# A change to a kernel

A Trainium2 kernel in raw Bass. Each change is traced through the code before it is run; then its result is given, and at the end why.

## The inputs

From the reference program:

~~~python
D_MODEL = 2048
BATCH = 1
SEQ = 512
DEPTH = 1
PLE_DIM = 256
D_FF = 4 * D_MODEL
MIX_WIDTH = D_MODEL
HG_WIDTH = MIX_WIDTH // 2
HG_HEAD_DIM = 128
HG_HEADS = HG_WIDTH // HG_HEAD_DIM
GLA_WIDTH = MIX_WIDTH - HG_WIDTH
GLA_HEADS = 4
GLA_DV = GLA_WIDTH // GLA_HEADS
GLA_DK = GLA_DV // 2
GLA_KEY_WIDTH = GLA_HEADS * GLA_DK
GLA_GATE_RANK = 16
GLA_GATE_NORM = 16.0
CONV_WIDTH = 4
CHUNK = 64
EPS = 1e-6
SPLIT_POINTS = (
    HG_WIDTH,
    2 * HG_WIDTH,
    3 * HG_WIDTH,
    4 * HG_WIDTH,
    4 * HG_WIDTH + GLA_KEY_WIDTH,
    4 * HG_WIDTH + 2 * GLA_KEY_WIDTH,
    4 * HG_WIDTH + 2 * GLA_KEY_WIDTH + GLA_WIDTH,
    4 * HG_WIDTH + 2 * GLA_KEY_WIDTH + 2 * GLA_WIDTH,
)
IN_WIDTH = 4 * HG_WIDTH + 2 * GLA_KEY_WIDTH + 2 * GLA_WIDTH + GLA_GATE_RANK
CONV_CH = 2 * GLA_KEY_WIDTH + GLA_WIDTH
kernel_name = "hgrn2_gla_parallel_hybrid"
_drawn_inputs = setup_inputs
def setup_inputs(seed: int = 0) -> dict:
    key = jax.random.key(seed)
    ks = jax.random.split(key, 24)
    f32 = jnp.float32
    def nrm(k, shape, scale):
        return jax.random.normal(k, shape, f32) * scale
    def gain(k, shape):
        return 1.0 + 0.02 * jax.random.normal(k, shape, f32)
    return {
        "x": nrm(ks[0], (BATCH, SEQ, D_MODEL), 1.0),
        "p": nrm(ks[1], (DEPTH, BATCH, SEQ, PLE_DIM), 1.0),
        "g_mix": gain(ks[2], (DEPTH, D_MODEL)),
        "w_in": nrm(ks[3], (DEPTH, D_MODEL, IN_WIDTH), D_MODEL ** -0.5),
        "lb_logits": nrm(ks[4], (DEPTH, HG_WIDTH), 1.0),
        "g_hg_norm": gain(ks[5], (DEPTH, HG_WIDTH)),
        "conv_w": nrm(ks[6], (DEPTH, CONV_WIDTH, CONV_CH), CONV_WIDTH ** -0.5),
        "w_gla_gate": nrm(ks[7], (DEPTH, GLA_GATE_RANK, GLA_KEY_WIDTH), GLA_GATE_RANK ** -0.5),
        "b_gla_gate": nrm(ks[8], (DEPTH, GLA_KEY_WIDTH), 0.1),
        "g_gla_norm": gain(ks[9], (DEPTH, GLA_WIDTH)),
        "w_out": nrm(ks[10], (DEPTH, MIX_WIDTH, D_MODEL), MIX_WIDTH ** -0.5),
        "g_mlp": gain(ks[11], (DEPTH, D_MODEL)),
        "w_up": nrm(ks[12], (DEPTH, D_MODEL, D_FF), D_MODEL ** -0.5),
        "w_down": nrm(ks[13], (DEPTH, D_FF, D_MODEL), D_FF ** -0.5),
        "g_ple": gain(ks[14], (DEPTH, D_MODEL)),
        "w_pg": nrm(ks[15], (DEPTH, D_MODEL, D_MODEL), D_MODEL ** -0.5),
        "w_pp": nrm(ks[16], (DEPTH, PLE_DIM, D_MODEL), PLE_DIM ** -0.5),
        "g_final": gain(ks[17], (D_MODEL,)),
    }
def setup_inputs(seed=0):
    import zlib
    import numpy as np
    out = dict(_drawn_inputs(seed))
    spreads = {}
    factors = {'g_mix': 2.698,
     'g_hg_norm': 88.39,
     'w_gla_gate': 4.88,
     'b_gla_gate': 41.476,
     'g_gla_norm': 93.001,
     'g_mlp': 11.916,
     'g_ple': 200.0,
     'g_final': 22.337,
     'p': 8.0,
     'w_pg': 8.0,
     'w_pp': 8.0}
    for name, (base, spread) in spreads.items():
        noise = np.random.default_rng([zlib.crc32(name.encode()), seed]).standard_normal(out[name].shape)
        drawn = base * np.exp(spread * noise) if base else spread * noise
        out[name] = __import__('jax').numpy.asarray(drawn.astype(out[name].dtype))
    for name, factor in factors.items():
        out[name] = (out[name] * factor).astype(out[name].dtype)
    return out
~~~

## The kernel

This version passes the check below. Parts that the changes do not touch are left out, as marked.

~~~python
import math
from contextlib import ExitStack
import concourse.bass as bass
from concourse import mybir
F32 = mybir.dt.float32
F32R = mybir.dt.float32r
BF16 = mybir.dt.bfloat16
U8 = mybir.dt.uint8
ALU = mybir.AluOpType
ACT = mybir.ActivationFunctionType
ds = bass.ds
P = 128
S = 512
# ... lines 14 to 82 left out
class Head:
    def __init__(self, kind, h):
        self.gla = kind == "gla"
        self.h = h
        self.H = HG_HEADS + h if self.gla else h
# ... lines 88 to 104 left out
        self.slot = first % 2
        self.turn = first // 2 + per // 2 * i
    def next(self):
        return Unit(self.first + 1, self.per, self.i)
def build(nc, x, p, g_mix, w_in, lb_logits, g_hg_norm, conv_w, w_gla_gate, b_gla_gate, g_gla_norm,
          w_out, g_mlp, w_up, w_down, g_ple, w_pg, w_pp, g_final, out):
    x_tok = x[0].rearrange("(t q) d -> q t d", q=P)
    p_tok = p[0, 0].rearrange("(t q) d -> q t d", q=P)
    out_tok = out[0].rearrange("(t q) d -> q t d", q=P)
    w_in_k = w_in[0].rearrange("(k q) n -> q k n", q=P)
    w_out_k = w_out[0].rearrange("(k q) n -> q k n", q=P)
    w_up_k = w_up[0].rearrange("(k q) n -> q k n", q=P)
    w_down_k = w_down[0].rearrange("(k q) n -> q k n", q=P)
    w_pg_k = w_pg[0].rearrange("(k q) n -> q k n", q=P)
    w_pp_k = w_pp[0].rearrange("(k q) n -> q k n", q=P)
    h_dram = nc.dram_tensor("h_scratch", (4, P, 4, S), F32, kind="Internal").ap()
    forms_dram = nc.dram_tensor("forms_scratch", (CHUNKS, 2 * PRODUCTS, P, PAIRS, HALF), F32, kind="Internal").ap()
    ctx = ExitStack()
    with ctx:
        def sb(name, shape, dt=F32, stack=None):
            return (stack or ctx).enter_context(nc.sbuf_tensor(name, shape, dt))
        def sem(name):
            return ctx.enter_context(nc.semaphore(name))
        def tile(t, i):
            return t[:, ds(i, 1), :].rearrange("q o s -> q (o s)")
        region0 = -(-nc.sbuf_base // 64) * 64
        u_hi = sb("u_hi", [P, KT, S], F32R)
        u_lo = sb("u_lo", [P, KT, S], F32R)
        w_raw = sb("w_raw", [P, 2, D])
# ... lines 134 to 140 stand in the diff
        lb_r = sb("lb_r", [P, HG_HEADS])
        lb = sb("lb", [P, HG_HEADS])
        minus_one_plus_lb = sb("minus_one_plus_lb", [P, HG_HEADS])
        one_col = sb("one_col", [P, 1])
        ln_scale_col = sb("ln_scale_col", [P, 1])
        ln_shift_col = sb("ln_shift_col", [P, 1])
        x_sum = sb("x_sum", [P, NT * NT])
        x_rs = sb("x_rs", [P, 3, NT])
        rs_u = sb("rs_u", [P, S])
        reg1, reg2 = ExitStack(), ExitStack()
        region1 = nc.sbuf_base
        y = sb("y", [P, KT, S], stack=reg1)
        inverse = y[:, KT - 2, :]
        code = y[:, KT - 1, :]
        w_gate = y[:, KT - 3, :]
        x_in = y[:, :, :].rearrange("q (t c) s -> q t (c s)", t=NT)
        def mx(name, shape, dt=F32):
            return sb(name, shape, dt, reg2)
        zf = mx("zf", [P, S])
        zq = mx("zq", [P, S])
        zv = mx("zv", [P, 2, S])
        kk = mx("kk", [P, S])
        b = mx("b", [P, S])
        tmp = mx("tmp", [P, 3, S])
        kl = mx("kl", [P, 4, 256])
        kk_back = mx("kk_back", [P, NT // 2, P])
        kd_back = mx("kd_back", [P, P])
        zv_back = mx("zv_back", [P, 2, NT // 2, P])
        ql = mx("ql", [P, 4, 256])
        conv_in = mx("conv_in", [P, CONV - 1 + S])
        masks = mx("masks", [P, LEVELS, 256], U8)
        mask_diag = mx("mask_diag", [P, S], U8)
# ... lines 173 to 178 stand in the diff
        decay01 = mx("decay01", [P, 1])
        w_gate_h = mx("w_gate_h", [P, P])
        x_square = zg[:, 0, :]
        x_rs_diag = norm[:, 2, :]
        rows1 = norm[:, 0, 0:P]
        rows2 = norm[:, 1, 0:P]
        mask_f = V[:, 0:2, :].rearrange("q a c -> q (a c)")
        reg2.close()
# ... lines 187 to 192 stand in the diff
        ring = at("ring", region1 + 4 * D, [P, 3, D])
        sums = at("sums", region2 + 11 * D, [P, 4, HALF])
        stage = at("stage", region2 + 4 * D, [P, PRODUCTS, 2, HALF], F32R)
        tok = at("tok", region2 + 13 * D, [P, 3, NT])
        rs_neg = at("rs_neg", region2 + 13 * D + 64, [P, NT])
        rs_mlp = at("rs_mlp", region2 + 13 * D + 128, [P, 2, NT])
        forms = at("forms", region0, [P, PRODUCTS, 2, 4 * HALF], F32R)
        xs = at("xs", region0, [P, 2, 4, 2, 2, 2, HALF], F32R)
        xd = at("xd", region1, [P, 2, KT // 2, 2, HALF], F32R)
        x11 = at("x11", region1 + KT * D, [P, KT // 2, 2, HALF], F32R)
        raw2 = at("raw2", region1 + KT * D + 8 * D, [P, 2, D])
        tsum = at("tsum", region2 + 4 * D, [P, 4, 4, HALF])
        up_s3 = at("up_s3", region2 + 11 * D, [P, KT // 2, P])
        minus_a = rs_u[:, 0:HALF]
        x1 = at("x1", region1, [P, 4, S], F32R)
        x2 = at("x2", region2, [P, 12, S], F32R)
        x3 = at("x3", region0, [P, 16, S], F32R)
        out_row0 = at("out_row0", region1, [P, D])
        out_rows = at("out_rows", region2, [P, 3, D])
        gate_e = at("gate_e", region0 + 16 * D, [P, NT, S])
        gate_inv = at("gate_inv", region0 + 20 * D, [P, 2, S])
        pp = at("pp", region0 + 22 * D, [P, NT, S])
        g_out = at("g_out", region0 + 26 * D, [P, D])
        squares = at("squares", region0 + 30 * D, [P, S])
        p_in = at("p_in", region0 + 32 * D, [P, NT, PLE])
        pp_raw = at("pp_raw", region0 + 34 * D, [P, 2, S])
        p_hi = at("p_hi", region0 + 36 * D, [P, 2, S], F32R)
        p_lo = at("p_lo", region0 + 38 * D, [P, 2, S], F32R)
        bank = [ctx.enter_context(nc.psum_tensor(f"bank{i}", [P, S], F32)) for i in range(8)]
# ... lines 222 to 226 left out
        pp_landed, g_landed, form_stored = sem("pp_landed"), sem("g_landed"), sem("form_stored")
        x_landed = [sem(f"x_landed{c}") for c in range(NT)]
        h_landed = sem("h_landed")
        out_stored = sem("out_stored")
        raw_landed = [sem("raw_landed0"), sem("raw_landed1")]
        mix_landed = sem("mix_landed")
        first_landed = [sem(f"first_landed{j}") for j in range(PARTS - 1)]
        first_hi, first_lo = sem("first_hi"), sem("first_lo")
        pool_step, vec_ps, vec_ready, lb_step, lb_exp = (
            sem("pool_step"), sem("vec_ps"), sem("vec_ready"), sem("lb_step"), sem("lb_exp"))
        w_hi_ready, w_lo_ready = sem("w_hi_ready"), sem("w_lo_ready")
        z_done, z_evac = sem("z_done"), sem("z_evac")
        u_hi_ready, u_lo_ready = sem("u_hi_ready"), sem("u_lo_ready")
        y_lo_ready = sem("y_lo_ready")
        u_read = sem("u_read")
        xT_ps = sem("xT_ps")
        x_squared, x_stat_step, x_stat_act = sem("x_squared"), sem("x_stat_step"), sem("x_stat_act")
        diag_ready, last_squared = sem("diag_ready"), sem("last_squared")
        stat_ps = sem("stat_ps")
        decay_act, decay_step = sem("decay_act"), sem("decay_step")
        b_ready = sem("b_ready")
        sig_step, sig_act = sem("sig_step"), sem("sig_act")
        gate_zeroed, alpha_w, alpha_ps, conv_step = (
            sem("gate_zeroed"), sem("alpha_w"), sem("alpha_ps"), sem("conv_step"))
        kk_turned = sem("kk_turned")
        diff_ready, exp_ready, level_ready = sem("diff_ready"), sem("exp_ready"), sem("level_ready")
        diag_done, scores_done, cross_done, vT_done = (
            sem("diag_done"), sem("scores_done"), sem("cross_done"), sem("vT_done"))
# ... lines 255 to 260 stand in the diff
        y_step, y_ready = sem("y_step"), sem("y_ready")
        a_ready, sum_step, form_hi, form_lo = sem("a_ready"), sem("sum_step"), sem("form_hi"), sem("form_lo")
        h_turned, x_raw, x_step, xs_sum = sem("h_turned"), sem("x_raw"), sem("x_step"), sem("xs_sum")
        x22_hi, x22_ready = sem("x22_hi"), sem("x22_ready")
        xd_hi, xd_ready, xs_hi, xs_ready = sem("xd_hi"), sem("xd_ready"), sem("xs_hi"), sem("xs_ready")
        h_saved = [sem(f"h_saved{i}") for i in range(3)]
        h_back = [sem(f"h_back{b}") for b in range(4)]
        up_landed = [[sem(f"up_landed{i}{u}") for u in range(2)] for i in range(2)]
        up_hi_ready, up_lo_ready, up_sum, up_done = (
            sem("up_hi_ready"), sem("up_lo_ready"), sem("up_sum"), sem("up_done"))
        up_copied, up_added, up_relu = sem("up_copied"), sem("up_added"), sem("up_relu")
        out_done, out_added, mix_squared = sem("out_done"), sem("out_added"), sem("mix_squared")
        mlp_step, mlp_act = sem("mlp_step"), sem("mlp_act")
        half_hi, half_lo, half_done, first_done, added = (
            sem("half_hi"), sem("half_lo"), sem("half_done"), sem("first_done"), sem("added"))
        w_sum, t3_ready = sem("w_sum"), sem("t3_ready")
        xg_turned, xg_hi, xg_lo = sem("xg_turned"), sem("xg_hi"), sem("xg_lo")
        h_squared, rs_step, rs_act = sem("h_squared"), sem("rs_step"), sem("rs_act")
        gate_done, exp_done, inv_act, gate_step, pp_placed = (
            sem("gate_done"), sem("exp_done"), sem("inv_act"), sem("gate_step"), sem("pp_placed"))
        out_squared, gained = sem("out_squared"), sem("gained")
        last_gained = sem("last_gained")
        tok_step, tok_act, tok_scaled, tok_scaled_act = (
            sem("tok_step"), sem("tok_act"), sem("tok_scaled"), sem("tok_scaled_act"))
        def right(t, lv):
            return t.rearrange("q (n c) -> q n c", c=2 << lv)[:, :, 1 << lv:2 << lv]
        def left(t, lv):
            return t.rearrange("q (n c) -> q n c", c=2 << lv)[:, :, 0:1 << lv]
        def halves(t, lv):
# ... lines 290 to 598 left out
        def _(pool):
# ... lines 600 to 603 left out
            pool.memset(ones[:], 1.0).then_inc(pool_step, 1)
# ... lines 605 to 669 left out
        def _(act):
            load_mix(act)
            act.preload_act_table_set("natural_log_exp_and_others")
            def split_hi(unit, done):
# ... lines 674 to 676 left out
                act.activation(w_hi[:, unit.slot, :], w_raw[:, unit.slot, :], ACT.Copy).then_inc(w_hi_ready, 1)
# ... lines 678 to 695 left out
            def forget_gate(hd):
                n = hd.before(5, 3)
                act.wait_ge(sig_step, SIG_V * hd.sigmoid("key") + 1)
                act.activation(tmp[:, 2, :], tmp[:, 0, :], ACT.Exp, scale=-1.0).then_inc(decay_act, 1)
                inverse_1_plus_exp(hd.sigmoid("key"), 1.0, tmp[:, 0, :])
                soft_part(n + 1)
                act.activation(tmp[:, 2, :], tmp[:, 2, :], ACT.Ln, bias=one_col[:, :],
                               scale=lb[:, ds(hd.h, 1)]).then_inc(decay_act, 1)
# ... lines 704 to 710 left out
            def level_exps(hd, levels):
                for lv in levels:
                    d = tmp[:, lv % 2, :]
                    act.wait_ge(diff_ready, LEVELS * hd.H + lv + 1)
                    act.activation(left(d, lv), left(d, lv), ACT.Exp, scale=-1.0)
                    act.activation(right(d, lv), right(d, lv), ACT.Exp).then_inc(exp_ready, 1)
            def cross_exps(hd):
                act.wait_ge(decay01_ready, hd.H + 1)
                kd, qd = tmp[:, 2, :], tmp[:, 0, :]
                for t in range(3):
                    act.activation(row(kd, t), row(b, t), ACT.Exp, scale=-1.0, bias=b[:, t * P + P - 1:t * P + P])
                act.activation(row(kd, 3), row(b, 0), ACT.Exp, scale=-1.0, bias=decay01[:, :])
                act.activation(qd[:, 0:2 * P], b[:, P:3 * P], ACT.Exp)
                act.activation(row(qd, 2), row(b, 3), ACT.Exp, bias=b[:, 3 * P - 1:3 * P])
                act.activation(row(qd, 3), row(b, 3), ACT.Exp).then_inc(cross_exp, 1)
            def place_cross(hd):
                act.wait_ge(cross_done, hd.H + 1)
                act.wait_ge(level_placed, LEVELS * (hd.H + 1))
                act.wait_ge(o_done, hd.H)
                act.activation(A[:, P:2 * P], bank[6][:, 2 * P:3 * P], ACT.Copy)
                act.activation(A[:, 9 * P:10 * P], bank[6][:, 3 * P:4 * P], ACT.Copy)
                act.activation(A[:, 2 * P:4 * P], bank[7][:, 0:2 * P], ACT.Copy)
                act.activation(A[:, 5 * P:7 * P], bank[7][:, 2 * P:4 * P], ACT.Copy).then_inc(cross_placed, 1)
            def place_values(hd):
                act.wait_ge(vT_done, hd.H + 1)
                for v in range(hd.vt):
                    last = act.activation(V[:, :, v * P:(v + 1) * P],
                                          bank[2 + v][:, :].rearrange("q (t c) -> q t c", c=P), ACT.Copy)
                last.then_inc(v_placed, 1)
            def output_gates(hd, between=None):
                for v in range(hd.vt):
                    silu(hd, "gate", v)
                    if v == 0 and between:
                        between()
            def square_o(hd):
                act.wait_ge(o_done, hd.H + 1)
                act.wait_ge(y_ready, hd.H)
# ... lines 748 to 753 stand in the diff
                def slot(j):
                    split_hi(hd.unit(j + 1), hd.unit(j).u)
                if prev:
                    slot(0)
                    place_cross(prev)
                    place_values(prev)
                    output_gates(prev, (lambda: alpha(hd)) if hd.gla else None)
# ... lines 761 to 770 stand in the diff
                    slot(2)
                if prev:
                    head_norm(prev)
                if hd.gla:
                    silu(hd, "conv", 1)
                    slot(3)
                level_exps(hd, range(EARLY + 1))
                slot(hd.late - 1)
                if hd.gla:
                    silu(hd, "conv", 2)
                if early_y:
                    early_y()
                if hd.gla:
                    silu(hd, "conv", 3)
                level_exps(hd, range(EARLY + 1, LEVELS - 1))
                if hd.gla:
                    slot(5)
                if next_y:
                    next_y()
                level_exps(hd, range(LEVELS - 1, LEVELS))
                cross_exps(hd)
            def part_hi(u, j):
                if u == 0 and j < PARTS - 1:
                    act.wait_ge(first_landed[j], 16)
                else:
                    act.wait_ge(raw_landed[u], 16)
                act.activation(w_hi[:, u, part_cols(j)], w_raw[:, u, part_cols(j)], ACT.Copy)\
                    .then_inc(first_hi if j < PARTS - 1 else w_hi_ready, 1)
            def square_x(n):
# ... lines 800 to 830 left out
            def split_y(tiles):
                for k in tiles:
                    act.activation(u_hi[:, k, :], y[:, k, :], ACT.Copy).then_inc(u_hi_ready, 1)
# ... lines 834 to 870 left out
            def x_direct_hi(i):
# ... lines 872 to 876 left out
                act.activation(form_up(0, i, 0), r11x, ACT.Copy).then_inc(xd_hi, 1)
                act.wait_ge(x_raw, 2 * i + 2)
                act.activation(form_up(1, i, 0), r21x, ACT.Copy).then_inc(xd_hi, 1)
            def x_last_hi(i):
                act.activation(form_up(6, i, 0), blocks_of_x(i)[3], ACT.Copy).then_inc(x22_hi, 1)
            def x_sums_hi(i):
                act.wait_ge(xs_sum, i + 1)
                act.wait_ge(z_done, U_OUT + 12 + i // 2 + 1)
                act.activation(x_sum_form(i, 0), x_sum_of(i), ACT.Copy).then_inc(xs_hi, 1)
            def up_hi(s):
# ... lines 887 to 897 left out
                act.activation(by_tile(hi_half(s)), source_up(p, j), ACT.Copy).then_inc(up_hi_ready, 1)
# ... lines 899 to 940 left out
            def forms_hi(p, sums_too=True):
# ... lines 942 to 945 left out
                act.activation(stage[:, FORM_A11, 0, :], a[0][:, 0:HALF], ACT.Copy).then_inc(form_hi, 1)
                act.activation(stage[:, FORM_A12:FORM_A12 + 2, 0, :], a[1].rearrange("q (r s) -> q r s", r=2), ACT.Copy)\
                    .then_inc(form_hi, 1)
                act.wait_ge(sum_step, 3 * p + 3)
                act.activation(stage[:, FORM_SUMS:, 0, :], sums[:, :, :], ACT.Copy).then_inc(form_hi, 1)
            def copy_up(p, dst, bk, sign, kind=ACT.Copy):
# ... lines 952 to 993 left out
            def down_hi(G, l):
# ... lines 995 to 1013 left out
                act.activation(hi_half(s), part(half_of(G, l), i), ACT.Copy).then_inc(half_hi, 1)
# ... lines 1015 to 1063 left out
            def gate_hi(r, pos):
# ... lines 1065 to 1073 left out
                act.activation(hi_half(s), src, ACT.Copy).then_inc(half_hi, 1)
# ... lines 1075 to 1102 left out
            def place_pp(q, t):
# ... lines 1104 to 1106 left out
                act.activation(pp[:, t, :], bank[4 * (q % 2) + t][:, :], ACT.Copy).then_inc(pp_placed, 1)
# ... lines 1108 to 1132 left out
            for r, (q, tiles) in enumerate(ROUNDS):
                for pos in range(GATE_HUS):
# ... lines 1135 to 1140 left out
                    if r == 0:
# ... lines 1142 to 1146 left out
                        if pos == 5:
                            for f in range(2):
                                act.wait_ge(xg_turned, KT + f + 1)
                                act.activation(p_hi[:, f, :], bank[2 + f][:, :], ACT.Copy).then_inc(xg_hi, 1)
# ... lines 1151 to 1158 left out
                    if r == LAST and pos == 6:
# ... lines 1160 to 1162 left out
                        act.activation(by_row(out_row(1)), h[:, :, P:2 * P], ACT.Copy,
# ... lines 1164 to 1172 left out
            act.activation(by_row(out_row(2)), h[:, :, 2 * P:3 * P], ACT.Copy, scale=tok[:, 1, 2:3])\
# ... lines 1174 to 1178 left out
            act.activation(by_row(out_row(3)[:, 0:D // 2]), h[:, 0:KT // 2, 3 * P:S], ACT.Copy, scale=tok[:, 1, 3:4])\
                .then_inc(tok_scaled_act, 1)
        @block.vector
        def _(v):
            def split_lo(unit):
                v.wait_ge(w_hi_ready, unit.u + 1)
                if isinstance(unit.u, int) and unit.u == U_CODE:
                    hi = w_hi[:, unit.slot, :].rearrange("q (k c) -> q k c", c=P)
                    raw = w_raw[:, unit.slot, :].rearrange("q (k c) -> q k c", c=P)
                    v.tensor_tensor(hi[:, :, P - 2 * RANK:P - RANK], raw[:, :, P - RANK:P],
                                    hi[:, :, P - RANK:P].bitcast(F32), ALU.subtract).then_inc(w_lo_ready, 1)
                    return
                v.tensor_tensor(w_lo[:, unit.slot, :], w_raw[:, unit.slot, :],
                                w_hi[:, unit.slot, :].bitcast(F32), ALU.subtract).then_inc(w_lo_ready, 1)
# ... lines 1193 to 1206 left out
            norm_bufs = [norm[:, i, :] for i in range(3)]
            def refine_inverse(n):
# ... lines 1209 to 1212 left out
                v.scalar_tensor_tensor(out=inverse, in0=ez[:], scalar=2.0, in1=inverse, op0=ALU.subtract,
# ... lines 1214 to 1240 left out
            def forget_gate(hd, between=None):
                v.wait_ge(z_evac, hd.unit(0).u + 1)
                v.wait_ge(cross_done, hd.H)
                v.wait_ge(sig_step, SIG_V * hd.sigmoid("key"))
                v.tensor_scalar(tmp[:, 0, :], zf[:], -LN_MAX, EXP_MAX, ALU.max, ALU.min).then_inc(sig_step, 1)
                if between:
                    between()
                n = hd.sigmoid("key")
                refine_inverse(n)
                v.tensor_scalar(back(kk_back[:, :, :]), tiles_of(inverse, 1), minus_one_plus_lb[:, ds(hd.h, 1)], None, ALU.mult)
                v.tensor_scalar(kk[:], inverse, minus_one_plus_lb[:, ds(hd.h, 1)], None, ALU.mult)\
                    .then_inc(sig_step, 1)
                v.wait_ge(decay_act, hd.before(5, 3) + 5)
                v.scalar_tensor_tensor(out=zf[:], in0=zf[:], scalar=0.0, in1=tmp[:, 1, :],
                                       op0=ALU.min, op1=ALU.subtract).then_inc(decay_step, 1)
                v.wait_ge(decay_step, 2 * hd.h + 1)
                v.tensor_tensor(zf[:], zf[:], tmp[:, 2, :], ALU.add).then_inc(decay_step, 1)
                v.wait_ge(decay_step, 2 * hd.h + 2)
                v.tensor_tensor_scan(b[:], scan_mask[:], zf[:], 0.0, ALU.mult, ALU.add).then_inc(b_ready, 1)
# ... lines 1260 to 1263 left out
            def alpha_out(hd):
                v.wait_ge(decay_act, hd.before(5, 3) + 3)
                v.scalar_tensor_tensor(out=zf[:], in0=zf[:], scalar=0.0, in1=tmp[:, 1, :],
                                       op0=ALU.min, op1=ALU.subtract).then_inc(decay_step, 1)
                v.wait_ge(decay_step, hd.before(2, 3) + 2)
                v.tensor_scalar(zf[:], zf[:], 1.0 / GATE_NORM, None, ALU.mult).then_inc(decay_step, 1)
                v.wait_ge(decay_step, hd.before(2, 3) + 3)
                v.tensor_tensor_scan(b[:], scan_mask[:], zf[:], 0.0, ALU.mult, ALU.add).then_inc(b_ready, 1)
                difference(hd, 0)
                difference(hd, 1)
            def conv(hd, i, dst, ct):
                n = (4 * hd.h + i) * 4
                tap = lambda j: vec1[:, ds(ct + V_CONV + 16 * j, 1)]
                v.wait_ge(z_evac, hd.unit((0, 1, 2, 3)[i]).u + 1)
                v.tensor_scalar(dst, conv_in[:, CONV - 1:CONV - 1 + S], tap(CONV - 1), None, ALU.mult)\
                    .then_inc(conv_step, 1)
                for j in range(CONV - 1):
                    v.wait_ge(conv_step, n + j + 1)
                    v.scalar_tensor_tensor(out=dst, in0=conv_in[:, j:j + S], scalar=tap(j), in1=dst,
                                           op0=ALU.mult, op1=ALU.add).then_inc(conv_step, 1)
                v.wait_ge(conv_step, n + CONV)
                clamp(hd, "conv", i, dst)
            def difference(hd, lv):
                L = LEVELS * hd.H
                if lv == 0:
                    v.wait_ge(b_ready, hd.H + 1)
                    v.wait_ge(level_ready, L)
                    v.wait_ge(cross_done, hd.H)
                if lv >= 2:
                    v.wait_ge(level_ready, L + lv - 1)
                bv = b[:, :].rearrange("q (n c) -> q n c", c=2 << lv)
                ref = bv[:, :, (1 << lv) - 1:1 << lv].to_broadcast([P, S // (2 << lv), 2 << lv])
                v.tensor_tensor(tmp[:, lv % 2, :].rearrange("q (n c) -> q n c", c=2 << lv), bv, ref,
                                ALU.subtract).then_inc(diff_ready, 1)
# ... lines 1298 to 1303 stand in the diff
                    d = tmp[:, lv % 2, :]
                    v.wait_ge(exp_ready, L + 1)
                    if lv >= 4:
                        v.wait_ge(scores_done, L - 3)
                    for odd in range(2):
                        v.tensor_tensor(packed(kl[:, lv % 4, :], lv, odd), left_of_tiles(kk[:, :], lv, odd),
                                        left_of_tiles(d, lv, odd), ALU.mult)
                    v.tensor_tensor(halves(ql[:, lv % 4, :], lv), right(zq[:, :], lv), right(d, lv), ALU.mult)\
                        .then_inc(level_ready, 1)
                    if lv + 2 < LEVELS:
                        difference(hd, lv + 2)
            def cross_decay(hd):
                v.wait_ge(b_ready, hd.H + 1)
                v.wait_ge(level_ready, LEVELS * (hd.H + 1))
                v.tensor_tensor(decay01[:], b[:, P - 1:P], b[:, 2 * P - 1:2 * P], ALU.add)\
                    .then_inc(decay01_ready, 1)
            def cross_products(hd):
                v.wait_ge(cross_exp, hd.H + 1)
                kd, qd = tmp[:, 2, :], tmp[:, 0, :]
                v.tensor_tensor(tiles_of(kd, 0)[:, 0:2, :], tiles_of(kd, 0)[:, 0:2, :], tiles_of(kk[:, :], 0)[:, 0:2, :],
                                ALU.mult)
                v.tensor_tensor(kd_back[:, ::-1], row(kd, 1), row(kk, 1), ALU.mult)
                v.tensor_tensor(row(kd, 3), row(kd, 3), row(kk, 0), ALU.mult)
                v.tensor_tensor(qd[:, 0:2 * P], qd[:, 0:2 * P], zq[:, P:3 * P], ALU.mult)
                q3 = zq[:, 3 * P:4 * P].rearrange("q (o c) -> q o c", o=1).to_broadcast([P, 2, P])
                qd3 = qd[:, 2 * P:4 * P].rearrange("q (o c) -> q o c", o=2)
                v.tensor_tensor(qd3, qd3, q3, ALU.mult).then_inc(cross_ready, 1)
            def counted(value):
                if not isinstance(value, int):
                    v.compute_val(value)
                return value
            def place_levels(hd, levels):
                for lv in levels:
                    bk, at = LEVEL_AT[lv]
                    shape = dict(i=NT, c=1 << lv)
                    scores = counted(LEVELS * hd.H + {0: 2, 2: 3}.get(lv, LEVELS))
                    cross = counted(hd.H + 1)
                    placed = counted(LEVELS * hd.H + lv)
# ... lines 1342 to 1352 left out
            def place_early(hd):
                diag, used = counted(hd.H + 1), counted(hd.H)
# ... lines 1355 to 1369 left out
            def head_mean(hd):
                v.wait_ge(norm_ps, hd.H + 1)
                mean_square(norm_bufs, bank[3][:, :], hd.vt * P, norm_step)
            def head_output(hd):
                refine(norm_bufs, norm[:, 1, :], norm_step, 5 * hd.H + 1, norm_act, 2 * hd.H + 2)
                v.wait_ge(norm_step, 5 * hd.H + 5)
                v.wait_ge(sig_step, SIG_V * (hd.sigmoid("gate", hd.vt - 1) + 1))
                for j in range(hd.vt):
                    n = hd.before(1, 3) + 2 * j
                    if j:
                        v.wait_ge(y_step, n)
                    gain = vec2[:, ds(hd.h * 2 + (W_GLA + j), 1)] if hd.gla else vec2[:, ds(hd.h + W_HG, 1)]
                    v.scalar_tensor_tensor(out=norm[:, 2, :], in0=bank[2 + 2 * j][:, :], scalar=gain,
                                           in1=norm[:, 1, :], op0=ALU.mult, op1=ALU.mult).then_inc(y_step, 1)
                    v.wait_ge(y_step, n + 1)
                    done = y_ready if j == hd.vt - 1 else y_step
                    v.tensor_tensor(tile(y, hd.h * 2 + (HG_HEADS + j) if hd.gla else hd.h), norm[:, 2, :],
                                    zg[:, j, :], ALU.mult).then_inc(done, 1)
            def iteration(hd, prev, early_y=None, next_y=None):
                def slot(j):
                    split_lo(hd.unit(j + 1))
                if prev:
                    slot(0)
                    place_levels(prev, range(EARLY, LEVELS))
                    if not hd.gla:
                        output_gate(prev)
                    elif prev.gla:
                        output_gate(prev, {0: lambda: alpha_in(hd), 1: lambda: alpha_out(hd)})
                    else:
                        output_gate(prev, {0: lambda: alpha_in(hd)}, {0: lambda: alpha_out(hd)})
                if prev is None:
                    slot(1)
                    v.wait_ge(stat_ps, 1)
                    v.tensor_copy(rs_u[:], bank[2][:, :]).then_inc(x_stat_step, 1)
                    v.wait_ge(x_stat_step, 8)
                evacuate(hd.unit(0), conv_in[:, CONV - 1:] if hd.gla else zf[:])
                if prev:
                    slot(1)
                if hd.gla:
# ... lines 1409 to 1418 stand in the diff
                else:
                    def query():
                        evacuate(hd.unit(1), zq[:])
                        slot(2)
                    forget_gate(hd, query)
                    difference(hd, 0)
                    difference(hd, 1)
                if prev:
                    slot(2)
                    head_mean(prev)
                if hd.gla:
                    conv(hd, 1, zq[:], hd.h)
                if prev:
                    head_output(prev)
                if hd.gla:
                    apply_silu(hd, "conv", 1, zq[:], float(P) ** -0.5)
                    evacuate(hd.unit(2), conv_in[:, CONV - 1:])
                    slot(3)
                v.wait_ge(sig_step, SIG_V * (hd.operands() + 1))
                if not hd.gla:
                    v.wait_ge(z_evac, hd.unit(1).u + 1)
                if prev is None:
                    v.wait_ge(pool_step, POOL_STEPS)
                level_products(hd, range(2 if hd.gla else EARLY + 1))
                if hd.gla:
                    conv(hd, 2, zv[:, 0, :], hd.h * 2 + 8)
                    level_products(hd, range(2, EARLY + 1))
                    evacuate(hd.unit(3), conv_in[:, CONV - 1:])
                    slot(4)
                    apply_values(hd, 0)
                else:
                    evacuate_values(hd.unit(2), None if prev else FIRST_BANK)
# ... lines 1451 to 1472 left out
            def part_lo(u, j):
# ... lines 1474 to 1478 left out
                v.tensor_tensor(w_lo[:, u, part_cols(j)], w_raw[:, u, part_cols(j)],
                                w_hi[:, u, part_cols(j)].bitcast(F32), ALU.subtract)\
# ... lines 1481 to 1484 left out
            for k in range(KT):
# ... lines 1486 to 1488 left out
                v.scalar_tensor_tensor(out=u_lo[:, k, :], in0=bank[2 + k % 6][:, :],
                                       scalar=vec1[:, V_MIX + k:V_MIX + k + 1],
                                       in1=u_hi[:, k, :].bitcast(F32), op0=ALU.mult,
                                       op1=ALU.subtract).then_inc(u_lo_ready, 1)
                if k == 6:
# ... lines 1494 to 1498 left out
                    v.tensor_tensor(lb_e[:], logit, logit, ALU.subtract).then_inc(lb_step, 1)
                if k == 11:
# ... lines 1501 to 1505 left out
                    v.tensor_tensor(lb[:], lb_e[:], lb_e[:], ALU.subtract).then_inc(lb_step, 1)
# ... lines 1507 to 1532 left out
            def split_y(tiles):
                for k in tiles:
                    v.wait_ge(u_hi_ready, KT + k + 1)
                    v.tensor_tensor(u_lo[:, k, :], y[:, k, :], u_hi[:, k, :].bitcast(F32), ALU.subtract)\
# ... lines 1537 to 1569 left out
            def x_direct_lo(i):
                r11x, r12x, r21x, r22x = blocks_of_x(i)
                v.wait_ge(xd_hi, 2 * i + 1)
                v.tensor_tensor(form_up(0, i, 1), r11x, form_up(0, i, 0).bitcast(F32), ALU.subtract)
                v.wait_ge(xd_hi, 2 * i + 2)
                v.tensor_tensor(form_up(1, i, 1), r21x, form_up(1, i, 0).bitcast(F32), ALU.subtract).then_inc(xd_ready, 1)
            def x_last_lo(i):
                v.wait_ge(x22_hi, i + 1)
                v.tensor_tensor(form_up(6, i, 1), blocks_of_x(i)[3], form_up(6, i, 0).bitcast(F32), ALU.subtract)\
                    .then_inc(x22_ready, 1)
            def x_sums_lo(i):
                v.wait_ge(xs_hi, i + 1)
                v.tensor_tensor(x_sum_form(i, 1), x_sum_of(i), x_sum_form(i, 0).bitcast(F32), ALU.subtract)\
                    .then_inc(xs_ready, 1)
            def up_lo(s):
                p, j = s // PRODUCTS, s % PRODUCTS
                v.wait_ge(up_hi_ready, s + 1)
                v.tensor_tensor(by_tile(lo_half(s)), source_up(p, j), by_tile(hi_half(s).bitcast(F32)), ALU.subtract)                    .then_inc(up_lo_ready, 1)
            def up_sum_3(p):
# ... lines 1589 to 1596 left out
                v.tensor_tensor(up_s3[:, :, :], block_up(p, 0, 0), block_up(p, 1, 0), ALU.subtract).then_inc(up_sum, 1)
            def up_sum_1(p):
                v.wait_ge(up_sum, 4 * p + 1)
                v.tensor_tensor(block_up(p, 1, 0), block_up(p, 1, 1), block_up(p, 1, 0), ALU.subtract).then_inc(up_sum, 1)
            def up_sum_2(p):
                v.wait_ge(up_sum, 4 * p + 2)
                v.wait_ge(up_lo_ready, PRODUCTS * p + 1)
                v.scalar_tensor_tensor(out=block_up(p, 0, 0), in0=block_up(p, 1, 0), scalar=-1.0, in1=block_up(p, 0, 0),
                                       op0=ALU.mult, op1=ALU.subtract).then_inc(up_sum, 1)
            def up_sum_4(p):
                v.wait_ge(up_sum, 4 * p + 3)
                v.wait_ge(up_lo_ready, PRODUCTS * p + 2)
                v.scalar_tensor_tensor(out=block_up(p, 0, 1), in0=block_up(p, 0, 0), scalar=-1.0, in1=block_up(p, 0, 1),
                                       op0=ALU.mult, op1=ALU.subtract).then_inc(up_sum, 1)
# ... lines 1611 to 1672 left out
            def forms_sum(p):
# ... lines 1674 to 1681 left out
                v.tensor_tensor(s1, a22, a21, ALU.subtract).then_inc(sum_step, 1)
                v.tensor_tensor(s3, a11, a21, ALU.subtract)
                v.wait_ge(sum_step, 3 * p + 1)
                v.scalar_tensor_tensor(out=ns2, in0=s1, scalar=-1.0, in1=a11, op0=ALU.mult, op1=ALU.subtract)\
                    .then_inc(sum_step, 1)
                v.wait_ge(sum_step, 3 * p + 2)
                v.scalar_tensor_tensor(out=s4, in0=ns2, scalar=-1.0, in1=a12, op0=ALU.mult, op1=ALU.subtract)\
                    .then_inc(sum_step, 1)
            def forms_lo(p):
                a1, a2 = araw[:, 2 * p % 4, :], araw[:, (2 * p + 1) % 4, :]
                v.wait_ge(form_hi, 3 * p + 1)
                v.tensor_tensor(stage[:, FORM_A11, 1, :], a1[:, 0:HALF], stage[:, FORM_A11, 0, :].bitcast(F32), ALU.subtract)
                v.wait_ge(form_hi, 3 * p + 2)
                v.tensor_tensor(stage[:, FORM_A12:FORM_A12 + 2, 1, :], a2.rearrange("q (r s) -> q r s", r=2),
                                stage[:, FORM_A12:FORM_A12 + 2, 0, :].bitcast(F32), ALU.subtract)
                v.wait_ge(form_hi, 3 * p + 3)
                v.tensor_tensor(stage[:, FORM_SUMS:, 1, :], sums[:, :, :], stage[:, FORM_SUMS:, 0, :].bitcast(F32),
                                ALU.subtract).then_inc(form_lo, 1)
            def half_of(G, l):
                return (r11, r21, r11, r12, r5, r21, r22)[l // 2](G)
            def down_lo(G, l):
                s = HUS * G + l
                v.wait_ge(half_hi, s + 1)
                v.tensor_tensor(lo_half(s), part(half_of(G, l), l % 2), hi_half(s).bitcast(F32), ALU.subtract)\
# ... lines 1706 to 1795 left out
            def turn_lo(n):
                v.wait_ge(xg_hi, n + 1)
                k = turn_tile(n)
                v.scalar_tensor_tensor(out=xg(n, 1), in0=bank[2 + n % 2][:, :], scalar=vec1[:, V_PLE + k:V_PLE + k + 1],
                                       in1=xg(n, 0).bitcast(F32), op0=ALU.mult, op1=ALU.subtract).then_inc(xg_lo, 1)
# ... lines 1801 to 1822 left out
            def gate_lo(r, pos):
# ... lines 1824 to 1829 left out
                v.tensor_tensor(lo_half(s), src, hi_half(s).bitcast(F32), ALU.subtract).then_inc(half_lo, 1)
# ... lines 1831 to 1841 left out
            def gate_add(q, t):
# ... lines 1843 to 1848 left out
                v.scalar_tensor_tensor(out=e, in0=e, scalar=2.0, in1=inv, op0=ALU.subtract, op1=ALU.mult)\
# ... lines 1850 to 1881 left out
            for r, (q, tiles) in enumerate(ROUNDS):
                for pos in range(GATE_HUS):
# ... lines 1884 to 1892 left out
                    if r == 0:
# ... lines 1894 to 1898 left out
                        if pos == 5:
                            for f in range(2):
                                v.wait_ge(xg_hi, KT + f + 1)
                                v.tensor_tensor(p_lo[:, f, :], bank[2 + f][:, :], p_hi[:, f, :].bitcast(F32), ALU.subtract)\
# ... lines 1903 to 1939 left out
        def _(pe):
# ... lines 1941 to 1959 left out
            def early_scores(hd):
# ... lines 1961 to 1963 left out
                pe.wait_ge(y_ready, hd.H)
# ... lines 1965 to 1969 left out
            def level_scores(hd, lv):
                pe.wait_ge(level_ready, LEVELS * hd.H + lv + 1)
# ... lines 1972 to 1976 left out
            def late_scores(hd, levels=range(EARLY, LEVELS - 1)):
                pe.wait_ge(level_placed, LEVELS * hd.H + EARLY)
                for lv in levels:
                    level_scores(hd, lv)
            def cross_scores(hd):
                pe.wait_ge(cross_ready, hd.H + 1)
                pe.wait_ge(cross_placed, hd.H)
                kd, qd = tmp[:, 2, :], tmp[:, 0, :]
                pe.matmul(bank[6][:, 2 * P:3 * P], row(kd, 0), row(qd, 0), start=True, stop=True)
                pe.matmul(bank[6][:, 3 * P:4 * P], row(kd, 2), row(qd, 3), start=True, stop=True)
                pe.matmul(bank[7][:, 0:2 * P], row(kd, 3), qd[:, P:3 * P], start=True, stop=True)
                pe.matmul(bank[7][:, 2 * P:4 * P], kd_back[:, :], qd[:, P:3 * P], start=True, stop=True)\
                    .then_inc(cross_done, 1)
            def values(hd):
                if hd.gla:
                    pe.wait_ge(sig_step, SIG_V * (hd.sigmoid("conv", 3) + 1))
                else:
                    pe.wait_ge(z_evac, hd.unit(2).u + 1)
                for v in range(hd.vt):
                    for t in range(NT):
                        last = pe.transpose(bank[2 + v][:, t * P:(t + 1) * P], zv_back[:, v, t // 2, :] if t % 2 else row(zv[:, v, :], t),
                                            ident[:, :])
                last.then_inc(vT_done, 1)
            def outputs(hd):
                pe.wait_ge(level_placed, LEVELS * (hd.H + 1))
                pe.wait_ge(cross_placed, hd.H + 1)
                pe.wait_ge(v_placed, hd.H + 1)
                for v in range(hd.vt):
                    for t in range(NT):
                        last = pe.matmul(bank[2 + 2 * v][:, t * P:S], V[:, t, v * P:(v + 1) * P],
                                         A[:, t * S:3 * P * t + S], start=(t == 0), stop=(t == NT - 1))
                last.then_inc(o_done, 1)
            def square_sums(hd):
                if isinstance(hd.h, int) and hd.H == HEADS - 1:
                    pe.wait_ge(osq_act, 2 * GLA_HEADS)
# ... lines 2012 to 2022 stand in the diff
                pe.wait_ge(level_placed, LEVELS * hd.H)
                pe.matmul(bank[5][:, :], w_gate_h[:, :], code, start=True, stop=True).then_inc(alpha_ps, 1)
            def first_iteration(hd):
                def step(j, k):
                    last = tri(bank[j][:, :], *wtiles(hd.unit(j), k), u_hi[:, k, :], u_lo[:, k, :], k == 0, k == KT - 1)
                    if k == KT - 1:
                        last.then_inc(z_done, 1)
                def parts(u, k):
                    if k % (KT // PARTS) == 0:
                        j = k * PARTS // KT
                        if j < PARTS - 1:
                            pe.wait_ge(first_lo, (PARTS - 1) * u + j + 1)
                        else:
                            pe.wait_ge(w_lo_ready, u + 1)
                for k in range(KT):
                    parts(0, k)
                    pe.wait_ge(u_lo_ready, k + 1)
                    step(0, k)
                    if k == 5:
                        turn_rows()
                    if k == 1:
                        x_tile(4)
                    if 1 <= k < KT - 4:
                        x_tile(k + 4)
                    if k == LAG:
                        pe.wait_ge(vec_ready, 2)
                    if k >= LAG:
                        parts(1, k - LAG)
# ... lines 2051 to 2055 left out
                pe.matmul(bank[2][:, :], ones[:, :], x_rs_diag, start=True, stop=True).then_inc(stat_ps, 1)
# ... lines 2057 to 2061 left out
            def iteration(hd, prev):
                between = {LATE_AT: lambda: late_scores(prev, range(EARLY, LEVELS)),
                           CROSS_AT: lambda: (cross_scores(prev), values(prev))}
# ... lines 2065 to 2067 left out
                outputs(prev)
                product(hd.unit(1), hd.unit(1).u, hd.unit(1).slot)
                square_sums(prev)
# ... lines 2071 to 2358 left out
~~~

## The check

Each version is built for the chip and then run in the instruction-level simulator with its race detector on. The run must end, and the outputs must be finite and agree with the reference within bounds. A version can fail by a data race, a semaphore race, a deadlock, NaN or inf, wrong values, a read of memory that it has not written, or a refusal by the build. The simulator fills memory that was never written with NaN and refuses most reads of bytes that still belong to an earlier tile.

## Change 1, to the kernel above

~~~diff
--- before.py
+++ after.py
@@ -134,7 +134,8 @@
         w_hi = sb("w_hi", [P, 2, D], F32R)
         w_lo = sb("w_lo", [P, 2, D], F32R)
         ident = sb("ident", [P, P])
-        ones = sb("ones", [P, P])
+        ones_r = sb("ones", [P, P], F32R)
+        ones = ones_r[:, :].bitcast(F32)
         vec1 = sb("vec1", [P, P])
         vec2 = sb("vec2", [P, N_VEC2])
         lb_e = sb("lb_e", [P, HG_HEADS])
@@ -173,6 +174,7 @@
         scan_mask = mx("scan_mask", [P, S], BF16)
         zg = mx("zg", [P, 2, S])
         ez = mx("ez", [P, S])
+        norm_at = nc.sbuf_base
         norm = mx("norm", [P, 3, S])
         A = mx("A", [P, NT * S])
         V = mx("V", [P, NT, 2 * P])
@@ -187,6 +189,8 @@
         reg1.close()
         def at(name, offset, shape, dt=F32):
             return nc.alloc_sbuf_tensor_at(name, shape, dt, offset=offset)
+        norm_parts = at("norm_parts", norm_at, [P, 3, S], F32R)
+        square_hi, square_lo = norm_parts[:, 1, :], norm_parts[:, 2, :]
         h = at("h", region1 + KT * D, [P, KT, S])
         region2 = region1 + 2 * KT * D
         araw = at("araw", region2, [P, 4, S])
@@ -255,6 +259,7 @@
         diag_placed, level_placed, cross_placed, v_placed = (
             sem("diag_placed"), sem("level_placed"), sem("cross_placed"), sem("v_placed"))
         decay01_ready, cross_exp, cross_ready = sem("decay01_ready"), sem("cross_exp"), sem("cross_ready")
+        osq_hi, osq_lo = sem("osq_hi"), sem("osq_lo")
         o_done, osq_act, osq_ready, osq_ready_hg, norm_ps = (
             sem("o_done"), sem("osq_act"), sem("osq_ready"), sem("osq_ready_hg"), sem("norm_ps"))
         norm_step, norm_act = sem("norm_step"), sem("norm_act")
@@ -748,6 +753,12 @@
                 for v in range(hd.vt):
                     act.activation(norm[:, v, :], bank[2 + 2 * v][:, :], ACT.Square)\
                         .then_inc(osq_act if hd.gla else osq_ready_hg, 1)
+            def square_parts(hd):
+                if hd.gla:
+                    act.wait_ge(osq_ready, hd.h + 1)
+                else:
+                    act.wait_ge(osq_ready_hg, hd.h + 1)
+                act.activation(square_hi, norm[:, 0, :], ACT.Copy).then_inc(osq_hi, 1)
             def head_norm(hd):
                 rms_ln_exp((norm[:, 0, :], norm[:, 1, :]), norm_step, 5 * hd.H + 1, norm_act, 2 * hd.H)
             def iteration(hd, prev, early_y=None, next_y=None):
@@ -761,10 +772,14 @@
                 slot(1)
                 if prev:
                     square_o(prev)
+                    if not prev.gla:
+                        square_parts(prev)
                 else:
                     slot(2)
                 if hd.gla:
                     silu(hd, "conv", 0)
+                    if prev.gla:
+                        square_parts(prev)
                 else:
                     forget_gate(hd)
                 if prev:
@@ -1298,6 +1313,9 @@
             def square_sum(hd):
                 v.wait_ge(osq_act, 2 * hd.h + 2)
                 v.tensor_tensor(norm[:, 0, :], norm[:, 0, :], norm[:, 1, :], ALU.add).then_inc(osq_ready, 1)
+            def square_rest(hd):
+                v.wait_ge(osq_hi, hd.H + 1)
+                v.tensor_tensor(square_lo, norm[:, 0, :], square_hi.bitcast(F32), ALU.subtract).then_inc(osq_lo, 1)
             def level_products(hd, levels):
                 for lv in levels:
                     L = LEVELS * hd.H + lv
@@ -1409,10 +1427,14 @@
                     conv(hd, 0, kk[:], hd.h + 4)
                     if prev.gla:
                         square_sum(prev)
+                    else:
+                        square_rest(prev)
                     apply_silu(hd, "conv", 0, kk[:], also=kk_back[:, :, :])
+                    if prev.gla:
+                        square_rest(prev)
                     evacuate(hd.unit(1), conv_in[:, CONV - 1:])
                 elif prev:
-                    forget_gate(hd)
+                    forget_gate(hd, lambda: square_rest(prev))
                     difference(hd, 0)
                     difference(hd, 1)
                     evacuate(hd.unit(1), zq[:])
@@ -2012,11 +2034,9 @@
                     pe.matmul(bank[3][:, :], ones[:, :], norm[:, 0, :], start=True, stop=False)
                     pe.matmul(bank[3][:, :], ones[:, :], norm[:, 1, :], start=False, stop=True).then_inc(norm_ps, 1)
                     return
-                if hd.gla:
-                    pe.wait_ge(osq_ready, hd.h + 1)
-                else:
-                    pe.wait_ge(osq_ready_hg, hd.h + 1)
-                pe.matmul(bank[3][:, :], ones[:, :], norm[:, 0, :], start=True, stop=True).then_inc(norm_ps, 1)
+                pe.wait_ge(osq_lo, hd.H + 1)
+                pe.matmul(bank[3][:, :], ones_r[:, :], square_hi, start=True, stop=False)
+                pe.matmul(bank[3][:, :], ones_r[:, :], square_lo, start=False, stop=True).then_inc(norm_ps, 1)
             def alpha(hd):
                 pe.wait_ge(alpha_w, hd.h + 1)
                 pe.wait_ge(z_evac, U_CODE + 1)
~~~

### Trace

1. The hunks, in order.
- `ones` becomes an F32 view of a new F32R tensor `ones_r`, same size.
- `norm_at = nc.sbuf_base` is taken just before `norm` is allocated.
- `norm_parts`, F32R [P,3,S], is placed at `norm_at`; `square_hi` is row 1, `square_lo` row 2.
- New semaphores `osq_hi`, `osq_lo`.
- ACT `square_parts`: waits `osq_ready` or `osq_ready_hg`, copies `norm[:,0]` to `square_hi`, increments `osq_hi`.
- ACT `iteration` calls it after `square_o(prev)` for an HG prev, after `silu(hd,"conv",0)` for a GLA prev.
- DVE `square_rest`: waits `osq_hi`, writes `square_lo`, increments `osq_lo`.
- DVE `iteration` calls it in three places.
- PE `square_sums`: two F32R matmuls into `bank[3]` behind `osq_lo`; the waits on `osq_ready` and `osq_ready_hg` leave PE.

2. Does `norm_parts` lie exactly on `norm`? The passing code rounds `region0` up to 64, so alignment matters for the first tensor. Before `norm` stand `zg` (2·512·4 = 4096 B), `ez` (2048 B) and `scan_mask` (1024 B), all multiples of 64. Whatever alignment those received carries to the base after `ez`, so `norm` starts at `norm_at`. `square_hi` is then the bytes of `norm[:,1]`, `square_lo` those of `norm[:,2]`. No space is added.

3. Counts. Heads run H = 0..7 (HG) and 8..11 (GLA). `square_parts` and `square_rest` are called once for every prev.
- hd=1, prev=0: ACT waits `osq_ready_hg>=1`, `osq_hi`→1; DVE waits 1, `osq_lo`→1; PE waits 1.
- hd=8, prev=7 (HG): ACT takes `if not prev.gla`, `osq_hi`→8; DVE takes the `else:` after `conv(hd,0,...)`, `osq_lo`→8.
- hd=9, prev=8 (GLA h=0): ACT waits `osq_ready>=1`, →9.
- hd=11, prev=10: 11.
- H=11 takes the early return of `square_sums`, behind `osq_act >= 2*GLA_HEADS`, and needs no `osq_lo`.

Each semaphore has one incrementing engine, one step per head, and every target is met by one increment only. `prev.gla` is evaluated inside `if prev`, or inside `if hd.gla`, where prev exists, since the first head is HG.

4. Deadlock, HG to HG. ACT order: `square_o(prev)`, `square_parts(prev)`, `forget_gate(hd)`. DVE `forget_gate` issues the clamp with `then_inc(sig_step,1)`, then `between()` = `square_rest`, which waits `osq_hi`. ACT's `square_parts` needs `o_done` and `y_ready >= prev.H` through `square_o`. `outputs(prev)` needs `level_placed` (DVE, earlier in the iteration), `cross_placed` and `v_placed` (ACT, earlier). ACT's `slot(1)` needs a weight slot freed by unit 0's product, which precedes `outputs`. DVE reaches `refine_inverse` only after `square_rest`, and ACT's sigmoid part stands after `square_parts`, so both queues agree on the order. PE's `square_sums` follows `product(unit 1)`, whose `w_lo` comes from DVE's `slot`, ahead of `forget_gate`. No cycle.

5. Deadlock, GLA. prev=7, hd=8: ACT does `square_parts` before `silu conv 0`; DVE does `conv`, `square_rest`, `apply_silu`. Consistent. prev GLA: ACT runs `square_o`, `silu conv 0`, `square_parts` (waits `osq_ready`). DVE runs `conv` with its clamp, `square_sum` (waits `osq_act`, increments `osq_ready`), `apply_silu`, `square_rest`. DVE's refine step in `apply_silu`, which stands before `square_rest`, needs ACT's silu, which stands before `square_parts`. The chain is acyclic.

6. `square_hi` write against earlier users of `norm[:,1]`.
- GLA: ACT wrote `norm[:,1]` in `square_o` (v=1), DVE read it in `square_sum`; the wait `osq_ready >= h+1` is the completion of that DVE add, and covers both.
- HG: the last reader is `head_output` of head H−1, `in1=norm[:,1,:]`. `square_o` waits `y_ready >= hd.H`, raised by the last instruction of that `head_output`, itself behind `y_step`. Closed.
- `rows2 = norm[:,1,0:P]` is set-up data used by `turn_rows`, consumed before any head produces output.

The same-engine read of `norm[:,0]` by `square_parts` is behind `osq_ready_hg`, attached to the Square itself.

7. `square_lo` write against earlier users of `norm[:,2]`. `head_output` of H−1 writes it and reads it, ending in `y_ready`. `square_rest` waits `osq_hi`, which comes after ACT's `y_ready` wait and the `osq_ready` wait, so the order holds through semaphores. `x_rs_diag = norm[:,2,:]` is read by PE for `stat_ps`; DVE waits `stat_ps >= 1` in the first iteration, before any `square_rest`. Its reads of `norm[:,0]` and `square_hi` follow `osq_hi`.

8. Later writers of rows 0..2 against the new readers. PE reads rows 1 and 2, and the second matmul raises `norm_ps`; the Trainium skill, "TensorE: Matmul & The Clock Gate", states matmuls complete in program order, so one increment covers both. `head_mean` waits `norm_ps >= H+1` before `mean_square`, `rms_ln_exp` waits `norm_step`, `refine` follows. The body of `mean_square` is left out. DVE's read of `norm[:,0]` in `square_rest` ends before `osq_lo`, hence before `norm_ps`. All later writes sit behind that point.

9. Do later reads through the name `norm` find bytes last written as `norm_parts`? After the matmuls, row 1 and row 2 belong to `norm_parts`. `head_output` writes `norm[:,2]` before reading it at `y_step >= n+1`. `rms_ln_exp` and `refine` take `norm[:,0]`, `norm[:,1]` and `norm_bufs`; before the change rows 1 and 2 held only spent data at this point, so they serve as outputs or scratch first, though the bodies are left out; row 0 still belongs to `norm`. For the last head, `square_o` writes rows 0 and 1 under `norm` before PE reads them. In the other direction, `square_hi` and `square_lo` are each written in full under their own name before DVE and PE read them.

10. `bank[3]`. The removed waits ordered the matmul after ACT's reads of banks 2 and 4 and after `place_values` reading `bank[3]`; `osq_lo` comes strictly later than `osq_ready`/`osq_ready_hg`, so nothing is lost. The group has `start=True` then `start=False` over all 512 columns, with no other matmul between.

11. Operand legality. Both matmul operands are F32R. `square_hi` is produced by an ACT Copy into F32R and `square_lo` by a DVE subtract into F32R, the kinds of producer the split needs: hi plus lo restores the fp32 square. `ones_r` is written only by `pool.memset(ones[:], 1.0)`, through the F32 view, and is then consumed as float32r. Whether the build demands an F32R-typed producer for a float32r matmul operand, the Trainium skill does not say; it treats float32r as a distinct type for DMA casts only. The value 1.0 is exact in any rounding. Slicing `ones[:]` on an access pattern is ordinary, and the remaining F32 matmuls read the same bytes through the view. This point stays open.

12. Weighing. Counts match, no wait cycle appears, and every printed access to rows 0..2 of `norm` is ordered by semaphores. The riskiest new access is the `square_hi` write over `norm[:,1]`, closed by `act.wait_ge(osq_ready, hd.h + 1)` and `act.wait_ge(y_ready, hd.H)`. The residual risks are a build refusal over the F32-written `ones_r` and an ownership complaint in helper bodies left out. The printed lines show no fault, so the forecast is a pass.

Verdict before the run: it passes the check (chance of passing: 62 in 100).

### Result

The version passed the check. It also gave the right result on a Trainium2 chip.

## Why change 1 passed

A near version read memory that it had not written, or went out of bounds:

~~~text
RuntimeError: Attempt to read data for sbuf tensor ones_r_50 (id: 49) accessed memory that's potentially conflicting with
  - ones (line 125, 
~~~

From that version to this one:

~~~diff
--- before.py
+++ after.py
@@ -135,6 +135,6 @@
         w_lo = sb("w_lo", [P, 2, D], F32R)
         ident = sb("ident", [P, P])
-        ones_at = nc.sbuf_base
-        ones = sb("ones", [P, P])
+        ones_r = sb("ones", [P, P], F32R)
+        ones = ones_r[:, :].bitcast(F32)
         vec1 = sb("vec1", [P, P])
         vec2 = sb("vec2", [P, N_VEC2])
@@ -192,5 +192,4 @@
         norm_parts = at("norm_parts", norm_at, [P, 3, S], F32R)
         square_hi, square_lo = norm_parts[:, 1, :], norm_parts[:, 2, :]
-        ones_r = at("ones_r", ones_at, [P, P], F32R)
         h = at("h", region1 + KT * D, [P, KT, S])
         region2 = region1 + 2 * KT * D
~~~

The most fragile place is a buffer seen under two types. `square_sums` now reads the all-ones matrix as `ones_r[:, :]`, while its printed writer is `pool.memset(ones[:], 1.0)`. The line `ones = ones_r[:, :].bitcast(F32)` makes both names one tensor, so the memset writes `ones_r` itself.

The near version kept `ones = sb("ones", [P, P])` and laid a second tensor over it with `ones_r = at("ones_r", ones_at, [P, P], F32R)`. No printed line writes under that second name, and the message names the pair: a read of `ones_r_50` conflicting with `ones`. The rule is the simulator's, shown in the message: most reads of bytes that still belong to another tensor are refused. On a chip the aliased bytes would likely hold 1.0 either way (not run).

The `at` overlay `norm_parts` stands in the passing kernel too. It is protected because `square_parts` writes `square_hi` and `square_rest` writes `square_lo` in full under that name, and PE reads them only behind `pe.wait_ge(osq_lo, hd.H + 1)`. The overwrite of `norm[:, 1, :]` is ordered by `act.wait_ge(y_ready, hd.H)` and, for GLA heads, `act.wait_ge(osq_ready, hd.h + 1)`.

The trace in hindsight. The forecast was right. Steps 6 to 9 decided it by ordering the accesses to `norm` and finding `square_hi` and `square_lo` written under their own name. Step 11 is wrong that float32r counts as a distinct type for DMA casts only: the page "PSUM — Partial Sum Buffer" also singles out float32r matmuls, as forcing `col_grp`. Step 11 noted that `ones_r` is written through its own view, but did not draw the ownership consequence that the near version exposes. The run settles step 11's doubt only for the F32-view memset of `ones_r`, and settles those of steps 8 and 9 about `mean_square`, `refine` and `rms_ln_exp`. Step 2 inferred the allocator's alignment. Step 3 assumed left-out code makes no split call for H=11. Steps 4, 5, 6 (`turn_rows`), 8 and 9 rested on left-out bodies.

To carry over. When a change places a second tensor of another dtype over existing SBUF bytes with `at`, check that each read under the new name follows a write under that name; a constant written once and read under both types can take a `bitcast` view of the same tensor instead.
